# A change to a kernel

A Trainium2 kernel in raw Bass. Each change is traced through the code before it is run; then its result is given, and at the end why.

## The inputs

From the reference program:

~~~python
D_MODEL = 1024
BATCH = 1
SEQ = 256
DEPTH = 1
D_MIX = D_MODEL
RWKV_WIDTH = D_MIX // 2
RWKV_HEAD_DIM = 64
RWKV_HEADS = RWKV_WIDTH // RWKV_HEAD_DIM
DECAY_LORA = 64
ICLR_LORA = 64
GATE_LORA = 128
GLA_V_WIDTH = D_MIX - RWKV_WIDTH
GLA_HEADS = 4
GLA_DV = GLA_V_WIDTH // GLA_HEADS
GLA_DK = GLA_DV // 2
GLA_K_WIDTH = GLA_HEADS * GLA_DK
GLA_GATE_LORA = 16
GLA_TAU = 16.0
GLA_CHUNK = 16
N_GROUPS = 4
EXPERTS_PER_GROUP = 8
N_EXPERTS = N_GROUPS * EXPERTS_PER_GROUP
TOP_K = 2
D_EXPERT = 512
MOE_BLOCK = 128
RMS_EPS = 1e-6
RWKV_GN_EPS = 64e-5
RWKV_SPLITS = (RWKV_WIDTH, RWKV_WIDTH, RWKV_WIDTH, DECAY_LORA, DECAY_LORA, ICLR_LORA, ICLR_LORA, GATE_LORA)
GLA_SPLITS = (GLA_K_WIDTH, GLA_K_WIDTH, GLA_V_WIDTH, GLA_GATE_LORA, GLA_GATE_LORA, GLA_V_WIDTH)
RWKV_COLS = sum(RWKV_SPLITS)
D_IN_PROJ = RWKV_COLS + sum(GLA_SPLITS)
DEPTH_2 = 2
N_EVEN = (DEPTH_2 + 1) // 2
N_ODD = DEPTH_2 // 2
Q_BLOCK = 128
EPS = 1e-6
SB_HEADS = 8
SB_HEAD_DIM = 64
MLA_HEADS = 8
def setup_inputs(seed=0):
    out = dict(first_inputs(seed))
    for name, value in second_inputs(seed + 1).items():
        if name != "x":
            out[name + "_2"] = value
    return out
def setup_inputs(seed=0):
    import zlib
    import numpy as np
    out = dict(_drawn_inputs(seed))
    spreads = {}
    factors = {'rw_ln_b': 4.122,
     'moe_b_coarse': 3.5,
     'moe_b_fine': 3.016,
     'att_q_latent_norm_2': 5.425,
     'att_kv_latent_norm_2': 3.754,
     'att_q_norm_2': 3.385,
     'att_k_norm_2': 4.162,
     'ssm_norm_2': 42.958,
     'ssm_a_re_2': 200.0,
     'dffn_norm_2': 5.68,
     'moe_norm_2': 4.348,
     'ssm_a_im_2': 2.9,
     'ssm_log_dt_2': 2.913,
     'ssm_b_re_2': 2.863,
     'ssm_b_im_2': 3.255,
     'ssm_c_re_2': 2.995,
     'ssm_c_im_2': 2.827}
    for name, (base, spread) in spreads.items():
        noise = np.random.default_rng([zlib.crc32(name.encode()), seed]).standard_normal(out[name].shape)
        drawn = base * np.exp(spread * noise) if base else spread * noise
        out[name] = jnp.asarray(drawn.astype(out[name].dtype))
    for name, factor in factors.items():
        out[name] = (out[name] * factor).astype(out[name].dtype)
    return out
~~~

## The kernel

This version passes the check below. Parts that the changes do not touch are left out, as marked.

~~~python
from contextlib import ExitStack
import numpy as np
import concourse.bass as bass
from concourse import mybir
F32 = mybir.dt.float32
ALU = mybir.AluOpType
ACT = mybir.ActivationFunctionType
AXX = mybir.AxisListType.X
P = 128
T = 256
TT = T // P
D = 1024
KT = D // P
CH = 64
NCH = T // CH
# ... lines 16 to 32 left out
MR, MN, MQK = 32, 64, 96
N_E1, F1 = 32, 512
N_E2, F2 = 8, 3584
FC = 512
# ... lines 37 to 42 stand in the diff
                  ("ln2", 8), ("att", 8), ("qlat", 2), ("kvlat", 1), ("dffn", 8), ("ssm", 8), ("moe", 8),
                  ("sd", 4), ("lre", 16), ("lim", 16), ("ldt", 16)):
    PAR[_name] = (_n, _c)
# ... lines 46 to 54 left out
def constants():
# ... lines 56 to 72 left out
    k["iota"] = np.tile(np.arange(CAP), (P, 1))
# ... lines 74 to 78 left out
    half = MR // 2
# ... lines 80 to 91 left out
class Ring:
    def __init__(self, banks, filled, emptied, stages):
        self.banks, self.filled, self.emptied = banks, filled, emptied
        self.at, n = {}, 0
        for name, count in stages:
            self.at[name] = n
            n += count
        self.total = n
    def bank(self, n):
        return self.banks[n % 4]
    def claim(self, pe, n):
        if n >= 4:
            pe.wait_ge(self.emptied, n - 3)
        return self.banks[n % 4]
    def take(self, eng, n):
        eng.wait_ge(self.filled, n + 1)
        return self.banks[n % 4]
    def landed(self, eng, n):
        eng.wait_ge(self.emptied, n + 1)
class Own:
    def __init__(self, eng, sem):
        self.eng, self.sem, self.n = eng, sem, 0
# ... lines 114 to 117 left out
    def settle(self):
        if self.n:
            self.eng.wait_ge(self.sem, self.n)
def block_kernel(nc, a, out):
    ctx = ExitStack()
    with ctx:
        def sb(name, shape, dt=F32, stack=None):
            return (stack or ctx).enter_context(nc.sbuf_tensor(name, shape, dt))
        def sem(name):
            return ctx.enter_context(nc.semaphore(name))
# ... lines 128 to 130 left out
        x_sb = sb("x_sb", [P, TT, D])
        xn = sb("xn", [P, TT, D])
        hT = sb("hT", [P, KT, T])
        st = sb("st", [P, 96])
        slot = [sb(f"slot{i}", [P, KT, FC]) for i in range(3)]
        def pcol(name, i=0, n=1):
            o = PAR[name][0] + i
            return par[:, o:o + n]
# ... lines 139 to 141 left out
        def cst(name, i=0, n=None):
            o, m = C0[name]
            n = m if n is None else n
            return con[:, o + i * n:o + i * n + n]
        ident = cst("ident")
        psum = [ctx.enter_context(nc.psum_tensor(f"ps{i}", [P, 512], F32)) for i in range(8)]
# ... lines 148 to 183 left out
        AR = sb("AR", [P, 4, TT, 2, P], stack=rw)
# ... lines 185 to 191 left out
        X = sca[:, 0, :].rearrange("p (h c) -> p h c", h=NH)
# ... lines 193 to 198 left out
        S = sb("S", [P, NCH, 4, HD], stack=rw)
# ... lines 200 to 223 left out
        ssm = ExitStack()
        sb("dense_part", [P, 10, T], stack=ssm)
        uT = sb("uT", [P, 4, T], stack=ssm)
# ... lines 227 to 238 left out
        ffn = ExitStack()
        sg = sb("sg", [P, 2, T], stack=ffn)
        hact = sb("hact", [P, 2, 4, T], stack=ffn)
        wr = sb("wr", [P, KT, 48], stack=ffn)
# ... lines 243 to 245 left out
        wexp = sb("wexp", [P, TT, N_E1], stack=ffn)
        msk = sb("msk", [P, TT, N_E1], stack=ffn)
        rank = sb("rank", [P, TT, N_E1], stack=ffn)
        cnt = sb("cnt", [P, 2], stack=ffn)
        over = sb("over", [P, 1], mybir.dt.int32, stack=ffn)
        sel = sb("sel", [P, 2, TT, CAP], stack=ffn)
        selT = sb("selT", [CAP, T], stack=ffn)
        xgT = sb("xgT", [P, 2, KT, CAP], stack=ffn)
        sgx = sb("sgx", [CAP, FC], stack=ffn)
# ... lines 255 to 260 stand in the diff
        lora_in = sem("lora_in")
        up_in = sem("up_in")
        ssm_in = sem("ssm_in")
        router_in = sem("router_in")
        slot_in = [sem(f"slot_in{i}") for i in range(6)]
        v_filled, v_emptied = sem("v_filled"), sem("v_emptied")
        s_filled, s_emptied = sem("s_filled"), sem("s_emptied")
# ... lines 268 to 295 left out
        logit_exp = sem("logit_exp")
        silu_done = sem("silu_done")
        ranked = sem("ranked")
# ... lines 299 to 304 stand in the diff
        s5_h = sem("s5_h")
        y_sum = sem("y_sum")
        y_gelu = sem("y_gelu")
# ... lines 308 to 311 left out
        V = Ring(psum[0:4], v_filled, v_emptied, [
            ("ln1", 4), ("gl_z", 2)]
            + [(f"gl{d}_{n}", c) for d in range(DIRS) for n, c in (("q", 2), ("h", 2), ("y", 2))]
            + [("rw_p", 8), ("kk", 2)]
            + [(f"rw{d}_{n}", c) for d in range(DIRS) for n, c in (("t0", inv_items), ("t1", inv_items), ("s", 2), ("y", 2))]
            + [("bonus", 1), ("gate", 2), ("mixT", 4), ("wout", 4), ("ln2", 4), ("route1", 1), ("rank1", 1),
# ... lines 318 to 320 left out
        S_ = Ring(psum[4:8], s_filled, s_emptied, [
            ("gl_qk", 2), ("gl_v", 2), ("gl_g", 1), ("gl_og", 2), ("gl0_kt", 1), ("gl1_kt", 1),
            ("vt", 2)]
            + [(f"rw{d}_{n}", c) for d in range(DIRS) for n, c in (("lora", 4), ("t0", 8), ("t1", 8))]
            + [("lat", 2), ("sqk", 4), ("sv", 2), ("headsT", 8)]
            + [("pair", 4 * HP)]
            + [("ffn", 4 * NFC), ("glu", 4)])
        class Experts:
            def __init__(self, name, count, nfc, used, last_s, twos=None):
# ... lines 330 to 332 left out
                self.hid_filled, self.hid_emptied = sem(name + "_hid_filled"), sem(name + "_hid_emptied")
                self.out_filled, self.out_emptied = sem(name + "_out_filled"), sem(name + "_out_emptied")
                self.dense_silu = sem(name + "_dense_silu")
                self.x_filled, self.x_emptied = sem(name + "_x_filled"), sem(name + "_x_emptied")
                self.y_filled, self.y_emptied = sem(name + "_y_filled"), sem(name + "_y_emptied")
                self.z_filled, self.z_emptied = sem(name + "_z_filled"), sem(name + "_z_emptied")
                self.silu, self.sel_ready = sem(name + "_silu"), sem(name + "_sel_ready")
                self.sel_weighted = sem(name + "_sel_weighted")
                full = self.items(False, False)
# ... lines 342 to 378 left out
        for u in range(NFC):
            for j in range(3):
                use(f"f{u}_{j}", 3 * (u % 2) + j)
        for n, i in (("s0", 3), ("s1", 4), ("s2", 5)):
            use(n, i)
        moe2_use = list(uses)
# ... lines 385 to 390 stand in the diff
            with eng.If(flag > 1):
                dense(x)
            with eng.Else():
                if x.twos is None:
                    gathered(x)
# ... lines 396 to 406 left out
        def arrived(eng, name):
            i, n = loads[name]
            eng.wait_ge(slot_in[i], 16 * n)
# ... lines 410 to 415 left out
        def _(sp):
            def load(name, src, ring=None, item=None):
                if isinstance(ring, Ring):
                    sp.wait_ge(ring.filled, item + 1)
                elif ring is not None:
                    sp.wait_ge(ring, item)
                i, n = loads[name]
                sp.dma_start(slot[i][:, 0:src.shape[1], 0:src.shape[2]], src).then_inc(slot_in[i], 16)
            sp.dma_start(x_sb[:], a["x"][0].rearrange("(t p) d -> p t d", p=P)).then_inc(x_in, 16)
# ... lines 425 to 443 left out
            def unit(parity, gate, up, down, vwait, swait):
                s = 3 * parity
                if vwait is not None:
                    sp.wait_ge(gu_read, vwait)
                sp.dma_start(slot[s][:], gate.rearrange("(t p) n -> p t n", p=P)).then_inc(slot_in[s], 16)
                sp.dma_start(slot[s + 1][:], up.rearrange("(t p) n -> p t n", p=P)).then_inc(slot_in[s + 1], 16)
                if swait is not None:
                    sp.wait_ge(down_read, swait)
                sp.dma_start(slot[s + 2][:].rearrange("p a b -> p (a b)").rearrange("p (t n) -> p t n", t=4),
                             down.rearrange("(t p) n -> p t n", p=P)).then_inc(slot_in[s + 2], 16)
# ... lines 454 to 457 left out
            def pair_of_units(experts_, free):
                for part in range(3):
                    if free is not None and part != 1:
                        sp.wait_ge(down_read if part else gu_read, free)
                    for m, e in enumerate(experts_):
# ... lines 463 to 465 left out
                        if part == 2:
                            sp.dma_start(o[:].rearrange("p a b -> p (a b)").rearrange("p (t n) -> p t n", t=4),
                                         w.rearrange("(t p) n -> p t n", p=P)).then_inc(slot_in[3 * m + part], 16)
                        else:
                            sp.dma_start(o[:], w.rearrange("(t p) n -> p t n", p=P)).then_inc(slot_in[3 * m + part], 16)
# ... lines 471 to 485 left out
            for u in range(NFC):
                c = slice(u * FC, u * FC + FC)
                if u == 0:
                    vw, sw = None, None
                    sp.wait_ge(s_filled, S_.at["sqk"] + 4)
                elif u == 1:
                    vw, sw = None, None
                    sp.wait_ge(v_filled, V.at["wout2"] + 4)
# ... lines 494 to 498 left out
            load("s0", a["ssm_w_in_2"][0].rearrange("(t p) n -> p t n", p=P), gu_read, N_E1 + NFC - 1)
            glu = a["ssm_w_glu_2"][0].rearrange("(t p) n -> p t n", p=P)
            for n, k in (("s1", 0), ("s2", 1)):
                i, _ = loads[n]
                sp.wait_ge(down_read, N_E1 + NFC - 1)
# ... lines 504 to 522 stand in the diff
        @block.tensor
        def _(pe):
            def mm(o, l, r, start=True, stop=True):
                return nc.tensor.matmul(o, l, r, start=start, stop=stop)
# ... lines 527 to 567 left out
            for d in range(DIRS):
# ... lines 569 to 596 left out
                for e in range(2):
                    b = V.claim(pe, V.at[f"gl{d}_y"] + e)
                    o = 64 * e
                    for t in range(TT):
                        for k in range(2):
                            h, q = 2 * k + e, (2 * t + k) * P
                            for c in range(2):
                                g = 2 * t + c
                                first = g == order[0]
# ... lines 606 to 633 left out
            for d in range(DIRS):
# ... lines 635 to 644 left out
                for t in range(TT):
                    v, s = V.at[f"rw{d}_t{t}"], S_.at[f"rw{d}_t{t}"]
                    tk = slice(t * P, t * P + P)
                    for j in range(3):
                        b = S_.claim(pe, s + j)
                        for k in range(4):
                            src = AR[:, k, t, 0, :] if j == 0 else BKh[:, j - 1, k, tk]
# ... lines 652 to 816 left out
            def gathered(x):
                columns = [(m, slice(m * HALF, m * HALF + HALF)) for m in range(2)] if x.pair else [(0, slice(0, CAP))]
                def hidden(bank, b, half, parity, arrived_):
                    js = (half, 3 + half) if x.pair else (3 * parity + half,)
                    for j, count in zip(js, arrived_):
                        pe.wait_ge(slot_in[j], 16 * count)
                    for q in range(KT):
                        for m, c_ in columns:
                            last = mm(psum[bank % 4][c_, :], xgT[:, b, q, c_], slot[js[m]][:, q, :], q == 0, q == KT - 1)
                    last.then_inc(x.x_filled, 1)
                def gather(n, b, bank):
                    for j in range(2):
                        if n is not None:
                            pe.wait_ge(x.x_emptied, n + j - 3)
                        o = psum[(bank + j) % 4]
                        for k in range(4):
                            c = (4 * j + k) * P
                            for t in range(TT):
                                last = mm(o[:, k * CAP:k * CAP + CAP], xn[:, t, c:c + P], sel[:, b, t, :],
                                          t == 0, t == 1)
                        last.then_inc(x.x_filled, 1)
                def turn_hidden(n, bank, up_item):
                    pe.wait_ge(x.x_emptied, up_item + 1)
                    o = psum[bank % 4]
                    for f in range(4):
                        last = nc.tensor.transpose(o[:, f * CAP:f * CAP + CAP], hsb[:, f * P:f * P + P], ident)
                    last.then_inc(x.x_filled, 1)
                def down_proj(n, c, parity, arrived_, before):
# ... lines 845 to 860 left out
                def scatter(e):
                    pe.wait_ge(x.y_emptied, 2 * e + 4)
                    for j in range(4):
                        pe.wait_ge(x.z_emptied, 4 * e + j + 1)
                        t, c = j // 2, j % 2
                        mm(psum[6 + j % 2][:, :], selT[:, t * P:t * P + P],
                           yacc[:, c * 512:c * 512 + 512]).then_inc(x.z_filled, 1)
# ... lines 868 to 909 left out
                def one_pair(i, k, base, first, last):
# ... lines 911 to 918 left out
                    if not last:
                        pe.wait_ge(x.sel_ready, e + 2)
# ... lines 921 to 925 left out
                    pe.wait_ge(x.x_emptied, base + at["selT"] - 3)
# ... lines 927 to 931 left out
                pe.wait_ge(x.sel_ready, 1)
# ... lines 933 to 939 left out
                up_item = n - len(x.items(False, True)) + x.items(False, True).index(f"up{x.nfc - 1}")
                turn_hidden(n, x.phase(1, False) + len(x.items(False, True)), up_item)
# ... lines 942 to 948 stand in the diff
                mm(b[:, 0:n], cst("before"), msk[:, 0, 0:n])
                mm(b[:, n:2 * n], cst("before"), msk[:, 1, 0:n], True, False)
                mm(b[:, n:2 * n], cst("ones"), msk[:, 0, 0:n], False, True)
                mm(b[:, 2 * n:3 * n], cst("ones"), msk[:, 0, 0:n], True, False)
# ... lines 953 to 959 stand in the diff
            pe.wait_ge(router_in, 16)
            b = V.claim(pe, V.at["route1"])
# ... lines 962 to 968 stand in the diff
            w = arrived(pe, "a3")
            for t in range(TT):
# ... lines 971 to 1021 left out
            for h in range(NH):
# ... lines 1023 to 1047 left out
                for k in range(2):
                    o = 64 * k
                    src = pTt[:, k, :]
# ... lines 1051 to 1100 left out
            for t in range(TT):
                for c in range(2):
                    for r, ring in ((1, S_), (0, V)):
# ... lines 1104 to 1107 left out
                        last.then_inc(ring.filled, 1)
            pe.wait_ge(normed, 6)
            turn(V.at["moe"])
            V.landed(pe, V.at["moe"] + 3)
            pe.wait_ge(router_in, 32)
            b = V.claim(pe, V.at["route2"])
# ... lines 1114 to 1120 stand in the diff
            def f(o, i, func, bias=0.0, scale=1.0, **k):
                return nc.scalar.activation(o, i, func, bias=bias, scale=scale, **k)
            def root(name, o, i):
                act.wait_ge(meansq, ROOTS.index(name) + 1)
# ... lines 1125 to 1138 left out
            for t in range(TT):
                b = S_.take(act, S_.at["gl_og"] + t)
                f(ogs[:, t, :], b[:, :], ACT.Silu).then_inc(S_.emptied, 1)
# ... lines 1142 to 1148 left out
            for d in range(DIRS):
                end = 0 if d else CH - 1
                cend = gc[:, :, :].rearrange("p k (c s) -> p (k c) s", s=CH)[:, :, end]
                flat = gc[:, :, :].rearrange("p a b -> p (a b)")
# ... lines 1153 to 1202 left out
            def dense(x):
                with act.Fori(0, x.count * x.nfc) as i:
                    gates(0, 4 * i, 4, x.hid_filled, x.hid_emptied, x.dense_silu)
            def gathered(x):
# ... lines 1207 to 1267 left out
            f(p16(0), pcol("ldt", 0, 16), ACT.Exp).then_inc(s5_val, 1)
# ... lines 1269 to 1278 left out
            for t in range(TT):
                for c in range(2):
                    n = 2 * t + c
                    b = S_.take(act, S_.at["glu"] + n)
                    if n:
                        V.landed(act, V.at["glu"] + n - 1)
                    f(gsig, b[:, :], ACT.Sigmoid).then_inc(S_.emptied, 1)
            root("moe", st[:, 4:6], st[:, 2:4])
            act.wait_ge(logit_max, 2)
# ... lines 1288 to 1294 stand in the diff
            vec = nc.vector
            def tt(o, x, y, op):
                return vec.tensor_tensor(o, x, y, op)
            def ts(o, x, s1, op0, s2=None, op1=None):
                return vec.tensor_scalar(o, x, s1, s2, op0, op1) if op1 is not None else \
                    vec.tensor_scalar(o, x, s1, None, op0)
            def stt_(o, x, s, y, op0, op1):
                return vec.scalar_tensor_tensor(out=o, in0=x, scalar=s, in1=y, op0=op0, op1=op1)
            def do(ins):
                own(ins)
                own.settle()
            def signal(ins, s, value):
                ins.then_inc(s, 1)
                dve.wait_ge(s, value)
            def flat(x):
                return x.rearrange("p a b -> p (a b)")
            def spread(col, n):
                return col.unsqueeze(2).to_broadcast([col.shape[0], col.shape[1], n])
            def tiled(x, n):
                return x.unsqueeze(1).to_broadcast([x.shape[0], n, x.shape[1]])
            def rooted_(name):
                dve.wait_ge(rooted, ROOTS.index(name) + 1)
            def mean_square(name, i, o, n, eps):
                signal(ts(o, i, 1.0 / n, ALU.mult, eps, ALU.add), meansq, ROOTS.index(name) + 1)
            def norm(name, dst=None):
# ... lines 1320 to 1327 left out
                for t in range(TT):
                    ins = ts((dst or xn)[:, t, :], x_sb[:, t, :], st[:, 6 + t:7 + t], ALU.mult)
# ... lines 1330 to 1364 left out
            for d in range(DIRS):
# ... lines 1366 to 1393 left out
                for i in (1, 2):
                    for k in range(2):
                        c = order[i]
                        ins = stt_(gS[:, order[i + 1], k, :], gS[:, c, k, :], gPc[:, k * NCH + c:k * NCH + c + 1],
# ... lines 1398 to 1609 left out
            for t in range(TT):
# ... lines 1611 to 1616 left out
                do(ts(st[:, 14 + t:15 + t], top[:, t, 0:1], -1.0, ALU.mult))
            signal(ts(st[:, 10:12], st[:, 8:10], -1.0, ALU.mult), logit_max, 1)
            dve.wait_ge(logit_exp, 2)
            do(ts(st[:, 18:20], st[:, 18:20], 1.0, ALU.add))
            do(tt(st[:, 18:20], st[:, 18:20], st[:, 12:14], ALU.mult))
# ... lines 1622 to 1628 stand in the diff
                    dve.wait_ge(vf, n + f + 1)
                    dve.wait_ge(done, silus + f + 1)
# ... lines 1631 to 1636 stand in the diff
                        dve.wait_ge(sf, sn + 2 * t + c + 1)
                        b = S_.bank(sp_ + 2 * t + c)
                        o = x_sb[:, t, c * 512:c * 512 + 512]
                        stt_(o, b[:, :], weight(t), o, ALU.mult, ALU.add).then_inc(se, 1)
                dve.sem_inc(down_read, 1)
# ... lines 1642 to 1651 stand in the diff
            def gathered(x):
                gain = "moe" if x is moe2 else "ln2"
                each = 2 if x.pair else 1
                def choose(e, b):
                    for t in range(TT):
                        for m in range(each):
                            n_ = CAP // each
                            ins = ts(sel[:, b, t, m * n_:m * n_ + n_], cst("iota")[:, 0:n_],
                                     rank[:, t, bass.ds(each * e + m, 1)], ALU.is_equal)
                    ins.then_inc(x.sel_ready, 1)
                def weigh(e, b):
                    dve.wait_ge(x.sel_ready, e + 1)
                    for t in range(TT):
                        for m in range(2):
                            o = sel[:, b, t, m * HALF:m * HALF + HALF]
                            ins = ts(o, o, wexp[:, t, bass.ds(2 * e + m, 1)], ALU.mult)
                    ins.then_inc(x.sel_weighted, 1)
                def take(n):
                    dve.wait_ge(x.x_filled, n + 1)
                def places(n, bank, b):
                    for j in range(2):
                        take(n + j)
                        for k in range(4):
                            c = 4 * j + k
                            ins = ts(xgT[:, b, c, :], psum[(bank + j) % 4][:, k * CAP:k * CAP + CAP], pcol(gain, c),
                                     ALU.mult)
                        ins.then_inc(x.x_emptied, 1)
                def outputs(e):
                    for h in range(2):
                        dve.wait_ge(x.y_filled, 2 * e + h + 1)
                        vec.tensor_copy(yacc[:, h * 512:h * 512 + 512], psum[4 + h][:, :]).then_inc(x.y_emptied, 1)
                    dve.sem_inc(down_read, each)
                def add(e):
                    dve.wait_ge(x.z_emptied, 4 * e + 2)
                    for j in range(4):
                        t, c = j // 2, j % 2
                        dve.wait_ge(x.z_filled, 4 * e + j + 1)
                        o = x_sb[:, t, c * 512:c * 512 + 512]
                        if x.pair:
                            ins = tt(o, psum[6 + j % 2][:, :], o, ALU.add)
                        else:
                            ins = stt_(o, psum[6 + j % 2][:, :], wexp[:, t, bass.ds(e, 1)], o, ALU.mult, ALU.add)
                        ins.then_inc(x.z_emptied, 1)
# ... lines 1695 to 1719 left out
                            vec.tensor_copy(selT[:, :], psum[(ph + at["selT"]) % 4][:, 0:T]).then_inc(x.x_emptied, 1)
                def turn(n, bank):
                    take(n)
                    vec.tensor_copy(hTs[:, :, :].rearrange("p a b -> p (a b)"),
                                    psum[bank % 4][:, :]).then_inc(x.x_emptied, 1)
                def one_pair(i, k, base, first, last):
# ... lines 1726 to 1730 left out
                    dve.wait_ge(x.silu, e + 1)
                    dve.sem_inc(x.x_emptied, 1)
# ... lines 1733 to 1735 left out
                    tt(hsb[:, :], psum[(ph + at["up0"]) % 4][:, :], sgx[:, :], ALU.mult).then_inc(x.x_emptied, 1)
                    dve.sem_inc(gu_read, 2)
# ... lines 1738 to 1742 left out
                    vec.tensor_copy(selT[:, :], psum[(ph + at["selT"]) % 4][:, 0:T]).then_inc(x.x_emptied, 1)
                dve.sem_inc(x.y_emptied, 2)
                dve.sem_inc(x.z_emptied, 2)
# ... lines 1746 to 1754 left out
                vec.tensor_copy(hTs[:, :, :].rearrange("p a b -> p (a b)"),
                                psum[(x.phase(1, False) + len(x.items(False, True))) % 4][:, :]).then_inc(x.x_emptied, 1)
# ... lines 1757 to 1762 stand in the diff
                for t in range(TT):
                    do(ts(msk[:, t, 0:n], lm[:, t, 0:n], top[:, t, 1:2], ALU.is_ge))
# ... lines 1765 to 1775 stand in the diff
            either(dve, moe1, dense, gathered)
            norm("lnf", x_sb)
            signal(tt(x_sb[:, :, :], x_sb[:, :, :], tiled(row("lnf"), TT), ALU.mult), mixed, 3)
# ... lines 1779 to 1796 left out
            for k in range(3):
                j = V.at["lat"] + k // 2
                b = V.take(dve, j)
                ins = ts(latT[:, k, :], b[:, (k % 2) * T:(k % 2) * T + T],
                         pcol("qlat", k) if k < 2 else pcol("kvlat"), ALU.mult)
                if k:
                    ins.then_inc(V.emptied, 1)
# ... lines 1804 to 1867 left out
                signal(tt(edge(lf), edge(lf), tiled(cst("before"), 2), ALU.mult), fails, h + 1)
# ... lines 1869 to 1886 left out
                signal(tt(edge(wT), edge(wT), tiled(cst("before"), 2), ALU.mult), w_ready, h + 1)
# ... lines 1888 to 2032 left out
            for t in range(TT):
                do(vec.max(top[:, t, :], lm[:, t, 0:8]))
                do(ts(st[:, 14 + t:15 + t], top[:, t, 0:1], -1.0, ALU.mult))
            signal(vec.memset(st[:, 92:93], 0.0), logit_max, 2)
            dve.wait_ge(logit_exp, 4)
            do(ts(st[:, 18:20], st[:, 18:20], 1.0, ALU.add))
            do(vec.reciprocal(st[:, 20:22], st[:, 18:20]))
# ... lines 2040 to 2046 stand in the diff
        "ssm_w_glu_2", "moe_router_2", "moe_w_gate_2", "moe_w_up_2", "moe_w_down_2"]
def layout(x):
    col = lambda v: v.reshape(-1, P).T
# ... lines 2050 to 2092 left out
~~~

## The check

Each version is built for the chip and then run in the instruction-level simulator with its race detector on. The run must end, and the outputs must be finite and agree with the reference within bounds. A version can fail by a data race, a semaphore race, a deadlock, NaN or inf, wrong values, a read of memory that it has not written, or a refusal by the build. The simulator fills memory that was never written with NaN and refuses most reads of bytes that still belong to an earlier tile.

## Change 1, to the kernel above

~~~diff
--- before.py
+++ after.py
@@ -37,6 +37,8 @@
 NFC = F2 // FC
 CAP = P
 HALF = CAP // 2
+FULL = 3
+UNITS = N_E2 * NFC
 PAR = {}
 _n = 0
 for _name, _c in (("ln1", 8), ("mu", 15), ("w0", 8), ("a0", 8), ("k_k", 4), ("k_a", 4), ("r_k", 4), ("gb", 4),
@@ -255,6 +257,16 @@
         hsb = sb("hsb", [CAP, FC], stack=ffn)
         hTs = sb("hTs", [P, 4, CAP], stack=ffn)
         yacc = sb("yacc", [CAP, D], stack=ffn)
+        xgh = sb("xgh", [P, 2, KT, HALF], stack=ffn)
+        selh = sb("selh", [P, 2, TT, CAP], stack=ffn)
+        selTh = sb("selTh", [CAP, T], stack=ffn)
+        yacch = sb("yacch", [CAP, FC], stack=ffn)
+        hTh = hTs[:, :, :].rearrange("p a b -> p (a b)")[:, 0:4 * HALF].rearrange("p (a b) -> p a b", a=4)
+        rank_o = sb("rank_o", [P, TT, N_E2], stack=ffn)
+        wexp_o = sb("wexp_o", [P, TT, N_E2], stack=ffn)
+        cnt8 = sb("cnt8", [P, 4, N_E2], stack=ffn)
+        hot = sb("hot", [P, 2, N_E2, N_E2], stack=ffn)
+        lineup = sb("lineup", [P, N_E2], mybir.dt.int32, stack=ffn)
         ffn.close()
         misc_in = sem("misc_in")
         x_in = sem("x_in")
@@ -299,6 +311,7 @@
         route_known = sem("route_known")
         gu_read = sem("gu_read")
         down_read = sem("down_read")
+        gate_read = sem("gate_read")
         s5_arg = sem("s5_arg")
         s5_val = sem("s5_val")
         s5_mat = sem("s5_mat")
@@ -385,6 +398,53 @@
         moe1_twos = Experts("twos", N_E1 // 2, 1, moe1_use, S_.at["rw1_t1"] + 7)
         moe1 = Experts("moe1", N_E1, 1, moe1_use, S_.at["rw1_t1"] + 7, moe1_twos)
         moe2 = Experts("moe2", N_E2, NFC, moe2_use, S_.at["glu"] + 3)
+        class Mixed:
+            def __init__(self):
+                self.filled, self.emptied = sem("mixed_filled"), sem("mixed_emptied")
+                self.gate_filled, self.silu = sem("mixed_gate_filled"), sem("mixed_silu")
+                self.sel_ready = sem("mixed_sel_ready")
+                self.y_filled, self.y_emptied = sem("mixed_y_filled"), sem("mixed_y_emptied")
+                self.yh_filled, self.yh_emptied = sem("mixed_yh_filled"), sem("mixed_yh_emptied")
+                full = [(k, c) for k in range(FULL) for c in range(NFC)]
+                half = [(k, c) for k in range(FULL, N_E2) for c in range(NFC)]
+                self.seq = []
+                for n in range(UNITS):
+                    lot = full if (n + 1) * FULL // N_E2 > n * FULL // N_E2 else half
+                    self.seq.append(lot.pop(0))
+                self.at = {u: n for n, u in enumerate(self.seq)}
+                self.chosen = sorted(range(N_E2), key=self.first)
+                stages = []
+                for k in self.gathers(-1):
+                    stages.append((("x", k), self.banks_of(k)))
+                for n in range(UNITS + 1):
+                    if n:
+                        stages.append((("hT", n - 1), 1))
+                    if n < UNITS:
+                        stages.append((("hid", n), 1))
+                    stages += [(("z", k), 4) for k in self.scatters(n)]
+                    stages += [(("x", k), self.banks_of(k)) for k in self.gathers(n)]
+                    stages += [(("selT", k), 1) for k in self.turns(n)]
+                stages += [(("z", k), 4) for k in self.scatters(UNITS + 1)]
+                self.ring = Ring(psum[0:4], self.filled, self.emptied, stages)
+            def full(self, k):
+                return k < FULL
+            def banks_of(self, k):
+                return 2 if self.full(k) else 1
+            def first(self, k):
+                return self.at[k, 0]
+            def ends(self, n):
+                return n >= 0 and self.seq[n][1] == NFC - 1
+            def gathers(self, n):
+                return [k for k in self.chosen if max(self.first(k) - 2, -1) == n]
+            def turns(self, n):
+                return [k for k in range(N_E2) if self.at[k, 2] == n]
+            def scatters(self, n):
+                return [k for k in range(N_E2) if self.at[k, NFC - 1] + 2 == n]
+            def lane(self, k):
+                return k if self.full(k) else k - FULL
+            def gates_before(self, n):
+                return sum(self.full(k) for k, _ in self.seq[:n])
+        mix2 = Mixed()
         def either(eng, x, dense, gathered):
             eng.wait_ge(route_known, 1 if x is moe1 else 2)
             flag = eng.value_load(over[0:1, 0:1], min_val=0, max_val=2)
@@ -504,19 +564,26 @@
                 sp.dma_start(slot[i][:].rearrange("p a b -> p (a b)").rearrange("p (t n) -> p t n", t=4),
                              glu[:, :, k * D:k * D + D]).then_inc(slot_in[i], 16)
             g2_, u2_, d2_ = a["moe_w_gate_2"][0], a["moe_w_up_2"][0], a["moe_w_down_2"][0]
-            unit(0, g2_[0][:, 0:FC], u2_[0][:, 0:FC], d2_[0][0:FC, :], N_E1 + NFC, N_E1 + NFC)
-            sp.wait_ge(v_emptied, V.at["glu"] + 4)
-            sp.wait_ge(s_filled, S_.at["glu"] + 4)
-            unit(1, g2_[0][:, FC:2 * FC], u2_[0][:, FC:2 * FC], d2_[0][FC:2 * FC, :], None, None)
+            sp.wait_ge(v_filled, V.at["ssm"] + 4)
             sp.dma_start(wr[:, :, 0:8], a["moe_router_2"][0].rearrange("(t p) n -> p t n", p=P)).then_inc(router_in, 16)
-            with sp.Fori(1, N_E2 * NFC // 2) as i:
-                for s in range(2):
-                    n = 2 * i + s
-                    e, c = n // NFC, (n % NFC) * FC
-                    unit(s, g2_[bass.ds(e, 1), :, bass.ds(c, FC)].rearrange("o k n -> (o k) n"),
-                         u2_[bass.ds(e, 1), :, bass.ds(c, FC)].rearrange("o k n -> (o k) n"),
-                         d2_[bass.ds(e, 1), bass.ds(c, FC), :].rearrange("o k n -> (o k) n"),
-                         N_E1 + NFC + n - 1, N_E1 + NFC + n - 1)
+            sp.wait_ge(route_known, 2)
+            expert_of = {}
+            for n, (k, c) in enumerate(mix2.seq):
+                if c == 0:
+                    expert_of[k] = sp.value_load(lineup[0:1, k:k + 1], min_val=0, max_val=N_E2 - 1)
+                e, cols, s = bass.ds(expert_of[k], 1), slice(c * FC, c * FC + FC), 3 * (n % 2)
+                if n >= 2:
+                    sp.wait_ge(gate_read, n - 1)
+                sp.dma_start(slot[s][:], g2_[e, :, cols].rearrange("o (t p) n -> p (o t) n", p=P)
+                             ).then_inc(slot_in[s], 16)
+                if n >= 2:
+                    sp.wait_ge(gu_read, N_E1 + NFC + n - 1)
+                sp.dma_start(slot[s + 1][:], u2_[e, :, cols].rearrange("o (t p) n -> p (o t) n", p=P)
+                             ).then_inc(slot_in[s + 1], 16)
+                if n >= 2:
+                    sp.wait_ge(down_read, N_E1 + NFC + n - 1)
+                sp.dma_start(slot[s + 2][:].rearrange("p a b -> p (a b)").rearrange("p (t n) -> p t n", t=4),
+                             d2_[e, cols, :].rearrange("o (t p) n -> p (o t) n", p=P)).then_inc(slot_in[s + 2], 16)
             sp.wait_ge(out_ready, 1)
             sp.dma_start(out[0].rearrange("(t p) d -> p t d", p=P), x_sb[:]).then_inc(out_done, 16)
             sp.wait_ge(out_done, 16)
@@ -942,7 +1009,129 @@
                 i = x.count // 2 - 1
                 down_proj(n, x.nfc - 1, (x.nfc + x.nfc - 1) % 2, loaded(i, 1, x.nfc - 1, 2), x.count - 1)
                 scatter(x.count - 1)
-            def experts(x, rank_item):
+            def packed(x):
+                m, ring = mix2, mix2.ring
+                def gather(k):
+                    lane, b = m.lane(k), m.lane(k) % 2
+                    pe.wait_ge(m.sel_ready, m.chosen.index(k) + 1)
+                    src, width = (sel, CAP) if m.full(k) else (selh, HALF)
+                    per = FC // width
+                    for j in range(m.banks_of(k)):
+                        o = ring.claim(pe, ring.at["x", k] + j)
+                        for q in range(per):
+                            c = (per * j + q) * P
+                            for t in range(TT):
+                                last = mm(o[:, q * width:q * width + width], xn[:, t, c:c + P],
+                                          src[:, b, t, 0:width], t == 0, t == 1)
+                        last.then_inc(ring.filled, 1)
+                def weights(n, j):
+                    s = 3 * (n % 2) + j
+                    pe.wait_ge(slot_in[s], 16 * (x.used[s] + n // 2 + 1))
+                    return slot[s]
+                def hidden(n, part):
+                    k, c = m.seq[n]
+                    b = m.lane(k) % 2
+                    if part == 0 and c == 0:
+                        ring.landed(pe, ring.at["x", k] + m.banks_of(k) - 1)
+                    if m.full(k):
+                        w = weights(n, part)
+                        if part == 0:
+                            if m.gates_before(n):
+                                pe.wait_ge(m.silu, max(i for i in range(n) if m.full(m.seq[i][0])) + 1)
+                            o = psum[7]
+                        else:
+                            o = ring.claim(pe, ring.at["hid", n])
+                        for q in range(KT):
+                            last = mm(o[:, :], xgT[:, b, q, :], w[:, q, :], q == 0, q == KT - 1)
+                        last.then_inc(ring.filled if part else m.gate_filled, 1)
+                        return
+                    if part == 0:
+                        o = ring.claim(pe, ring.at["hid", n])
+                        weights(n, 0)
+                        weights(n, 1)
+                    else:
+                        o = ring.bank(ring.at["hid", n])
+                    s = 3 * (n % 2)
+                    for q in range(4 * part, 4 * part + 4):
+                        for h in range(2):
+                            last = mm(o[64 * h:64 * h + 64, :], xgh[:, b, q, :], slot[s + h][:, q, :],
+                                      q == 0, q == KT - 1)
+                    if part:
+                        last.then_inc(ring.filled, 1)
+                def turn_hidden(n):
+                    ring.landed(pe, ring.at["hid", n])
+                    o = ring.claim(pe, ring.at["hT", n])
+                    w = CAP if m.full(m.seq[n][0]) else HALF
+                    for f in range(4):
+                        last = nc.tensor.transpose(o[:, f * w:f * w + w], hsb[0:w, f * P:f * P + P], ident[0:w, 0:w])
+                    last.then_inc(ring.filled, 1)
+                def down_proj(n):
+                    k, c = m.seq[n]
+                    w = weights(n, 2)[:].rearrange("p a b -> p (a b)").rearrange("p (t n) -> p t n", t=4)
+                    ring.landed(pe, ring.at["hT", n])
+                    lane = m.lane(k)
+                    if m.full(k):
+                        if c == 0 and lane:
+                            pe.wait_ge(m.y_emptied, 2 * lane)
+                        for h in range(2):
+                            for f in range(4):
+                                last = mm(psum[4 + h][:, :], hTs[:, f, :], w[:, f, h * 512:h * 512 + 512],
+                                          c == 0 and f == 0, c == NFC - 1 and f == 3)
+                            if c == NFC - 1:
+                                last.then_inc(m.y_filled, 1)
+                    else:
+                        if c == 0 and lane:
+                            pe.wait_ge(m.yh_emptied, lane)
+                        for f in range(4):
+                            for h in range(2):
+                                last = mm(psum[6][64 * h:64 * h + 64, :], hTh[:, f, :],
+                                          w[:, f, h * 512:h * 512 + 512],
+                                          c == 0 and f == 0, c == NFC - 1 and f == 3)
+                        if c == NFC - 1:
+                            last.then_inc(m.yh_filled, 1)
+                    if c < NFC - 1:
+                        last.then_inc(down_read, 1)
+                def scatter(k):
+                    if m.full(k):
+                        pe.wait_ge(m.y_emptied, 2 * m.lane(k) + 2)
+                    else:
+                        pe.wait_ge(m.yh_emptied, m.lane(k) + 1)
+                    ring.landed(pe, ring.at["selT", k])
+                    for j in range(4):
+                        t, c = j // 2, j % 2
+                        o = ring.claim(pe, ring.at["z", k] + j)
+                        if m.full(k):
+                            last = mm(o[:, :], selT[:, t * P:t * P + P], yacc[:, c * 512:c * 512 + 512])
+                        else:
+                            r = slice(64 * c, 64 * c + 64)
+                            last = mm(o[:, :], selTh[r, t * P:t * P + P], yacch[r, :])
+                        last.then_inc(ring.filled, 1)
+                def turn_choice(k):
+                    o = ring.claim(pe, ring.at["selT", k])
+                    for t in range(TT):
+                        last = nc.tensor.transpose(o[:, t * P:t * P + P],
+                                                   (sel if m.full(k) else selh)[:, m.lane(k) % 2, t, :], ident)
+                    last.then_inc(ring.filled, 1)
+                for k in m.gathers(-1):
+                    gather(k)
+                for n in range(UNITS + 1):
+                    if n < UNITS:
+                        hidden(n, 0)
+                    if n:
+                        turn_hidden(n - 1)
+                    if n < UNITS:
+                        hidden(n, 1)
+                    if n:
+                        down_proj(n - 1)
+                    for k in m.scatters(n):
+                        scatter(k)
+                    for k in m.gathers(n):
+                        gather(k)
+                    for k in m.turns(n):
+                        turn_choice(k)
+                for k in m.scatters(UNITS + 1):
+                    scatter(k)
+            def experts(x, rank_item, sparse):
                 pe.wait_ge(ranked, 1 if x is moe1 else 2)
                 b = V.claim(pe, rank_item)
                 n = x.count
@@ -953,7 +1142,7 @@
                 mm(b[:, 2 * n:3 * n], cst("ones"), msk[:, 1, 0:n], False, True).then_inc(V.filled, 1)
                 V.landed(pe, rank_item)
                 S_.landed(pe, x.last_s)
-                either(pe, x, dense, gathered)
+                either(pe, x, dense, sparse)
             pe.wait_ge(normed, 2)
             turn(V.at["ln2"])
             V.landed(pe, V.at["ln2"] + 3)
@@ -962,7 +1151,7 @@
             for t in range(TT):
                 last = project(b[:, t * 36:t * 36 + 36], wr, t, 0, 36)
             last.then_inc(V.filled, 1)
-            experts(moe1, V.at["rank1"])
+            experts(moe1, V.at["rank1"], gathered)
             pe.wait_ge(normed, 3)
             turn(V.at["att"])
             V.landed(pe, V.at["att"] + 3)
@@ -1114,7 +1303,7 @@
             for t in range(TT):
                 last = project(b[:, t * 8:t * 8 + 8], wr, t, 0, 8)
             last.then_inc(V.filled, 1)
-            experts(moe2, V.at["rank2"])
+            experts(moe2, V.at["rank2"], packed)
         @block.scalar
         def _(act):
             own = Own(act, act_own)
@@ -1288,7 +1477,19 @@
             for t in range(TT):
                 f(wexp[:, t, 0:8], lm[:, t, 0:8], ACT.Exp, bias=st[:, 14 + t:15 + t])
                 f(st[:, 18 + t:19 + t], top[:, t, 1:2], ACT.Exp, bias=st[:, 14 + t:15 + t]).then_inc(logit_exp, 1)
-            either(act, moe2, dense, gathered)
+            def packed(x):
+                m, ring = mix2, mix2.ring
+                for n, (k, c) in enumerate(m.seq):
+                    if m.full(k):
+                        act.wait_ge(m.gate_filled, m.gates_before(n) + 1)
+                        src, rows_ = psum[7], slice(0, CAP)
+                    else:
+                        src, rows_ = ring.take(act, ring.at["hid", n]), slice(0, HALF)
+                    act.sem_inc(gate_read, 1)
+                    if n:
+                        ring.landed(act, ring.at["hid", n - 1])
+                    f(sgx[rows_, :], src[rows_, :], ACT.Silu).then_inc(m.silu, 1)
+            either(act, moe2, dense, packed)
         @block.vector
         def _(dve):
             own = Own(dve, dve_own)
@@ -1622,7 +1823,7 @@
             do(vec.reciprocal(st[:, 20:22], st[:, 18:20]))
             for t in range(TT):
                 top_two(0, 32, t, True)
-            def unit(hid, out_, n, sn, credit, silus, parity, weight):
+            def unit(hid, out_, n, sn, credit, silus, parity, weight, both=False):
                 vf, ve, vp, done = hid
                 sf, se, sp_ = out_
                 for f in range(4):
@@ -1631,6 +1832,8 @@
                     b = V.bank(vp + f)
                     tt(hact[:, parity, f, :], b[:, T:2 * T], sg[:, f % 2, :], ALU.mult).then_inc(ve, 1)
                 dve.sem_inc(gu_read, 1)
+                if both:
+                    dve.sem_inc(gate_read, 1)
                 dve.wait_ge(se, sn + credit)
                 for t in range(TT):
                     for c in range(2):
@@ -1642,10 +1845,15 @@
             def dense(x):
                 dve.sem_inc(x.hid_emptied, 4)
                 dve.sem_inc(x.out_emptied, 4)
+                if x is moe2:
+                    for u, (k, c) in enumerate(mix2.seq):
+                        unit((x.hid_filled, x.hid_emptied, 0, x.dense_silu), (x.out_filled, x.out_emptied, 0),
+                             4 * u, 4 * u, 4, 4 * u, u % 2, lambda t: wexp_o[:, t, k:k + 1], True)
+                    dve.wait_ge(x.out_emptied, 4 + 4 * UNITS)
+                    return
                 with dve.Fori(0, x.count * x.nfc // 2) as i:
                     for s in range(2):
-                        u = 2 * i + s
-                        e = u // x.nfc if x.nfc > 1 else u
+                        e = u = 2 * i + s
                         unit((x.hid_filled, x.hid_emptied, 0, x.dense_silu), (x.out_filled, x.out_emptied, 0),
                              4 * u, 4 * u, 4, 4 * u, s, lambda t: wexp[:, t, bass.ds(e, 1)])
                 dve.wait_ge(x.out_emptied, 4 + 4 * x.count * x.nfc)
@@ -1757,6 +1965,100 @@
                 outputs(x.count - 1)
                 add(x.count - 1)
                 dve.wait_ge(x.z_emptied, 4 * x.count + 2)
+            def packed(x):
+                m, ring = mix2, mix2.ring
+                def choose(k):
+                    dst, width, copies = (sel, CAP, 1) if m.full(k) else (selh, HALF, 2)
+                    for t in range(TT):
+                        for i in range(copies):
+                            ins = ts(dst[:, m.lane(k) % 2, t, i * width:i * width + width], cst("iota")[:, 0:width],
+                                     rank_o[:, t, k:k + 1], ALU.is_equal)
+                    ins.then_inc(m.sel_ready, 1)
+                def places(k):
+                    dst, width = (xgT, CAP) if m.full(k) else (xgh, HALF)
+                    per = FC // width
+                    for j in range(m.banks_of(k)):
+                        b = ring.take(dve, ring.at["x", k] + j)
+                        tt(dst[:, m.lane(k) % 2, per * j:per * j + per, :], b[:, :].rearrange("p (q c) -> p q c", q=per),
+                           spread(pcol("moe", per * j, per), width), ALU.mult).then_inc(ring.emptied, 1)
+                def turned_hidden(n):
+                    b = ring.take(dve, ring.at["hT", n])
+                    if m.full(m.seq[n][0]):
+                        vec.tensor_copy(flat(hTs[:, :, :]), b[:, :]).then_inc(ring.emptied, 1)
+                    else:
+                        vec.tensor_copy(flat(hTh), b[:, 0:4 * HALF]).then_inc(ring.emptied, 1)
+                def gated(n):
+                    b = ring.take(dve, ring.at["hid", n])
+                    dve.wait_ge(m.silu, n + 1)
+                    if m.full(m.seq[n][0]):
+                        tt(hsb[:, :], b[:, :], sgx[:, :], ALU.mult).then_inc(ring.emptied, 1)
+                    else:
+                        tt(hsb[0:HALF, :], b[HALF:CAP, :], sgx[0:HALF, :], ALU.mult).then_inc(ring.emptied, 1)
+                    dve.sem_inc(gu_read, 1)
+                def outputs(n):
+                    k, c = m.seq[n]
+                    if m.full(k):
+                        for h in range(2):
+                            dve.wait_ge(m.y_filled, 2 * m.lane(k) + h + 1)
+                            vec.tensor_copy(yacc[:, h * 512:h * 512 + 512], psum[4 + h][:, :]).then_inc(m.y_emptied, 1)
+                    else:
+                        dve.wait_ge(m.yh_filled, m.lane(k) + 1)
+                        vec.tensor_copy(yacch[:, :], psum[6][:, :]).then_inc(m.yh_emptied, 1)
+                    dve.sem_inc(down_read, 1)
+                def add(k):
+                    for j in range(4):
+                        t, c = j // 2, j % 2
+                        b = ring.take(dve, ring.at["z", k] + j)
+                        o = x_sb[:, t, c * 512:c * 512 + 512]
+                        stt_(o, b[:, :], wexp_o[:, t, k:k + 1], o, ALU.mult, ALU.add).then_inc(ring.emptied, 1)
+                def turned_choice(k):
+                    b = ring.take(dve, ring.at["selT", k])
+                    vec.tensor_copy((selT if m.full(k) else selTh)[:, :], b[:, 0:T]).then_inc(ring.emptied, 1)
+                for k in m.gathers(-1):
+                    choose(k)
+                for k in m.gathers(-1):
+                    places(k)
+                for n in range(UNITS + 1):
+                    for k in m.gathers(n):
+                        choose(k)
+                    if n:
+                        turned_hidden(n - 1)
+                    if n < UNITS:
+                        gated(n)
+                    if m.ends(n - 1):
+                        outputs(n - 1)
+                    for k in m.scatters(n):
+                        add(k)
+                    for k in m.gathers(n):
+                        places(k)
+                    for k in m.turns(n):
+                        turned_choice(k)
+                for k in m.scatters(UNITS + 1):
+                    add(k)
+                ring.landed(dve, ring.total - 1)
+            def in_order(b):
+                n = N_E2
+                iota = cst("iota")[:, 0:n]
+                key, pos, spare = cnt8[:, 1, :], cnt8[:, 2, :], cnt8[:, 3, :]
+                do(vec.tensor_copy(cnt8[:, 0, :], b[:, 2 * n:3 * n]))
+                do(stt_(key, cnt8[:, 0, :], float(n), iota, ALU.mult, ALU.subtract))
+                do(tt(hot[:, 0], tiled(key, n), spread(key, n), ALU.is_gt))
+                do(vec.tensor_reduce(pos, hot[:, 0], AXX, ALU.add))
+                do(tt(hot[:, 0], tiled(pos, n), spread(iota, n), ALU.is_equal))
+                own(tt(hot[:, 1], hot[:, 0], tiled(iota, n), ALU.mult))
+                own(ts(spare, cnt8[:, 0, :], HALF + 0.5, ALU.is_ge))
+                own.settle()
+                own(vec.tensor_reduce(key, hot[:, 1], AXX, ALU.add))
+                own(vec.tensor_reduce(cnt[:, 1:2], spare, AXX, ALU.add))
+                own.settle()
+                own(vec.tensor_copy(lineup[:, :], key))
+                do(ts(cnt[:, 1:2], cnt[:, 1:2], FULL + 0.5, ALU.is_ge, 2.0, ALU.mult))
+            def by_order():
+                n = N_E2
+                for src, dst in ((rank, rank_o), (wexp, wexp_o)):
+                    for t in range(TT):
+                        do(tt(hot[:, 1], hot[:, 0], tiled(src[:, t, 0:n], n), ALU.mult))
+                        do(vec.tensor_reduce(dst[:, t, :], hot[:, 1], AXX, ALU.add))
             def ranks(k, x, item):
                 n = x.count
                 own.settle()
@@ -1765,11 +2067,18 @@
                 signal(vec.memset(st[:, 92:93], 0.0), ranked, k)
                 b = V.take(dve, item)
                 own(vec.tensor_reduce(cnt[:, 0:1], b[:, 2 * n:3 * n], AXX, ALU.max))
+                if x is moe2:
+                    in_order(b)
                 stt_(rank[:, :, 0:n], b[:, 0:2 * n].rearrange("p (t e) -> p t e", t=TT), 1.0, msk[:, :, 0:n],
                      ALU.add, ALU.mult).then_inc(V.emptied, 1)
                 V.landed(dve, item)
                 own.settle()
                 do(ts(rank[:, :, 0:n], rank[:, :, 0:n], -1.0, ALU.add))
+                if x is moe2:
+                    do(ts(cnt[:, 0:1], cnt[:, 0:1], CAP + 0.5, ALU.is_ge))
+                    signal(stt_(over[:, :], cnt[:, 0:1], 2.0, cnt[:, 1:2], ALU.mult, ALU.max), route_known, k)
+                    by_order()
+                    return
                 do(ts(cnt[:, 1:2], cnt[:, 0:1], HALF + 0.5, ALU.is_ge))
                 signal(stt_(over[:, :], cnt[:, 0:1], CAP + 0.5, cnt[:, 1:2], ALU.is_ge, ALU.add), route_known, k)
             ranks(1, moe1, V.at["rank1"])
@@ -2040,7 +2349,7 @@
             for t in range(TT):
                 top_two(0, 8, t, True)
             ranks(2, moe2, V.at["rank2"])
-            either(dve, moe2, dense, gathered)
+            either(dve, moe2, dense, packed)
             vec.memset(st[:, 92:93], 0.0).then_inc(out_ready, 1)
 _RAW = ["x", "w_in", "rw_g2", "w_out", "moe_w_gate", "moe_w_up", "moe_w_down", "att_w_in_2", "att_w_q_up_2",
         "att_w_kv_up_2", "att_w_out_2", "dffn_w_gate_2", "dffn_w_up_2", "dffn_w_down_2", "ssm_w_in_2",
~~~

### Trace

1. Hunks in order.
 - Constants: FULL=3, UNITS=56.
 - ffn stack: xgh, selh, selTh, yacch, rank_o, wexp_o, cnt8, hot and lineup; hTh is a view of hTs.
 - New semaphore gate_read.
 - Class Mixed: a ring over psum[0:4], nine semaphores, the unit order `seq`.
 - SP: the router load into `wr[:, :, 0:8]` moves earlier. The expert loads become 56 unrolled units that wait on route_known, gate_read, gu_read and down_read.
 - PE, ACT and DVE: `packed`, using psum[4..7] and the ring.
 - DVE dense: unrolled over `mix2.seq`, with wexp_o.
 - DVE ranks: `in_order`, `by_order`, new flag arithmetic.

2. Unit order. `(n+1)*3//8 > n*3//8` makes n=2, 5, 7 full in each eight. That gives 21 full and 35 half units, which equals 3*7 and 5*7, so both lots empty exactly. `first(3)`=0, `first(0)`=2, and half expert 4 starts at the eighth half unit, n=11. gathers(-1) holds k with first-2 <= -1, which is k=3 alone; expert 0 has max(0,-1)=0 and is gathered in iteration 0.

3. Do ring items fill and empty in stage order? Stages per n are hT(n-1), hid(n), z, x, selT. PE issues turn_hidden(n-1), hidden(n,1), scatter, gather, turn_choice. DVE runs turned_hidden, gated, add, places, turned_choice. For a half unit PE claims hid(n) before hT(n-1), but the fill increment comes with part 1, after the transposes. Its claim needs only item hid-4 emptied, which lies before hT. The orders agree.

4. Can the three engines block each other? Before n=0 PE gathers expert 3 after sel_ready 1, and DVE chose first. ACT takes hid 0 and raises silu 1; DVE gated(0) then empties it. At a middle full unit, n=2, PE fills psum[7] after no earlier full unit, and at n=5 it waits silu 3, which ACT raises at n=2. At n=56 only hT 55 and its down projection remain, then scatters(57). No cycle appears.

5. down_read has two incrementers: PE for c<6, DVE in `outputs` for c=6. Can PE's increment for unit n-1 precede DVE's for n-2? `down_proj(n-1)` first waits `ring.landed(pe, ring.at["hT", n])`, emptied by DVE in iteration n, while the DVE increment for n-2 sits in iteration n-1. The other direction is held by y_filled or yh_filled. The counts are therefore ordered, and unit n's wait N_E1+NFC+n-1 means units 0..n-2 were read.

6. gate_read: ACT increments after gate_filled or hid filled, so the gate slot has been read; in dense DVE does it through `both`. Wait value n-1 covers units 0..n-2. Slot counts: `16 * (x.used[s] + n // 2 + 1)` matches one load per parity.

7. Buffers. hsb is rewritten by gated(n) after hid(n) is filled, which follows transposes of n-1 on PE. hTs is rewritten after hT(n-1) is filled, which follows down_proj(n-2). The Trainium skill states that matmuls complete in program order, so these close. selTh for the next half expert is turned at least three units after the last one's end, and the scatter sits at +2.

8. Operands. The half hidden writes columns 0-63 and 64-127 of one bank, different quadrants, so each start flag clears only its own bits, as the Trainium skill's PSUM page describes the zero region. The half scatter uses row tiles at partitions 0 and 64, but adjacent z items are in different ring banks. `tt(hsb[0:HALF, :], b[HALF:CAP, :], sgx[0:HALF, :], ...)` has one PSUM input and one SBUF input, so the two-SBUF quadrant hazard is not in play.

9. in_order. key=8*count-index is distinct per expert; pos counts larger keys; hot[i,b] marks expert b at place i; lineup is the sum of index by place. Each dependent step settles. cnt[:,1] becomes 2 when more than three experts exceed 64, and `over` is the max with the over-128 test. lineup is written before route_known 2, which SP awaits before value_load. Values stay in 0..7.

10. Dense: 56 units with `wexp_o[:, t, k:k+1]`, called inside the same trip, so the lambda sees the right k. `return` follows the final wait. This closes.

11. The moved router load. Before, `wr` was written after `sp.wait_ge(v_emptied, V.at["glu"] + 4)` and the matching s_filled wait, which is the end of the state-space block. Now the only new wait is `sp.wait_ge(v_filled, V.at["ssm"] + 4)`. Which point is that? `turn(V.at["moe"])` with `V.landed(pe, V.at["moe"] + 3)` and the ln2 and att twins show that a norm's stage is its four-item transpose of xn. "ssm" is among the norm names, so this value marks the start of the state-space block. The lines of that turn are left out.

12. Whose bytes does `wr` occupy then? The ssm stack begins `sb("dense_part", [P, 10, T], stack=ssm)` and then `uT = sb("uT", [P, 4, T], stack=ssm)`. The ffn stack begins sg [P,2,T], hact [P,2,4,T], then `wr [P, KT, 48]`. dense_part is 10*256*4=10240 bytes; sg plus hact is 2048+8192=10240 bytes. If both stacks open at the same base, wr (1536 bytes) lies on the first 1536 of uT's 4096 bytes. The placeholder's only sense is that the two stacks overlap while sg and hact must survive. The lines that close ssm are left out, but `ffn.close()` shows the pattern.

13. Is uT live after the ssm turn? It holds the 512-wide input of the block, four tiles by 256 tokens, produced from slot "s0" after the turn; its writer is in left-out lines. The DMA writes 8 of every 48 floats across uT[:,0,:] and half of uT[:,1,:]. No printed line makes a uT writer or reader wait for router_in; the only waiter is PE's `pe.wait_ge(router_in, 32)` before route2. A DMA is ordered by the waits that its issuer passes before it and through its completion semaphore; neither orders this load with `uT`, so its write and the uT accesses are unordered. Whichever lands last, one can be spoiled: uT receives router weights, or wr receives u values.

14. Does another wait on SP delay the load? The preceding glu loads wait on down_read at N_E1+NFC-1 and after, which belongs to the dense feed-forward block before. They do not reach the end of the state-space block. The old glu+4 waits are removed and nothing replaces them for wr. The expert slots are still covered by route_known 2; wr is not.

15. Weighing. The packed schedule, the counts and the sort hold up. The one fault is the early router load over uT, independent of which expert branch runs; it is an unordered DMA write against engine accesses, so the race detector should speak before the values are compared. Doubt remains over the left-out ssm lines. The forecast is a data race.

Verdict before the run: it fails with a data race (chance of passing: 24 in 100).

### Result

The version failed with a data race.

~~~text
RaceCondition: Single-core race (core 0)
WRITE(uT) without proper synchronization with prior op WRITE(wr) that updates router_in to 32, but this WRITE only waited on router_in >= 16. The prior op is SDMA packets on HWDGE queue of SP (qSPDynamicHW) engines 0,1,2,3,4,5,6,7,8,9,10,11,12,13,14,15 (#149 on engine 0).
Prior Instruction I-167 :  SP DMACopy wait:S[v_filled]>=299 out=[dt.float32@wr_set:[[384, 128], [48, 8], [1, 8]]] in=[dt.float32@in_moe_router_2_set:[[8, 128], [1024, 8], [1, 8]]] queue=qSPDynamicHW mode=Copy oob_is_err=True cce_op=AluOpType.bypass single_packet=False ant_dge_precooked=True  update:S[router_in]+=16
Current Instruction I-11179 : DVE TensorCopy wait:S[v_filled]>=300 out=[dt.float32@uT_set:[[1024, 128], [1, 512]]] in=[dt.float32@ps3_set:[[512, 128], [1, 512]]]  update:S[v_emptied]++1
~~~

## Trying a fix

Steps 11 to 14 found it: I-167 loads `wr` after `v_filled` 299, while I-11179, DVE's copy into `uT` at 300, waited only on `router_in` 16. The repair can hold the load until the state-space block ends; the removed `glu` waits mark that point.

~~~diff
--- before.py
+++ after.py
@@ -565,5 +565,6 @@
                              glu[:, :, k * D:k * D + D]).then_inc(slot_in[i], 16)
             g2_, u2_, d2_ = a["moe_w_gate_2"][0], a["moe_w_up_2"][0], a["moe_w_down_2"][0]
-            sp.wait_ge(v_filled, V.at["ssm"] + 4)
+            sp.wait_ge(v_emptied, V.at["glu"] + 4)
+            sp.wait_ge(s_filled, S_.at["glu"] + 4)
             sp.dma_start(wr[:, :, 0:8], a["moe_router_2"][0].rearrange("(t p) n -> p t n", p=P)).then_inc(router_in, 16)
             sp.wait_ge(route_known, 2)
~~~

With both `glu` waits back, the load into `wr` follows the block that uses `uT`, as in the passing kernel. Neither wait depends on `router_in` 32, so no cycle should form, and expert loads still wait for `route_known` 2. The main risk is a fault in the packed branch that the early race hid: its counters, buffers and ordering arithmetic had not been reached. Rechecking those printed lines found none. Chance of passing: 80 in 100.

The patched version passed the check.

The run confirms that the two restored waits cure the overlap by order; the check still watches both buffers, and the patched version was not run on a chip. That uT's last use falls before those waits rests on left-out lines, which the passing run bears out. The patch gives up only the load's overlap with the state-space block. Which branch of `either` ran is not printed, so the pass alone does not prove the packed path.

## Why change 1 failed

By the DMA page of the Trainium skill, only the full completion count shows that a DMA's data has landed; its start, too, must follow the last use by a compute engine of the bytes it overwrites. Before the change, the two waits ahead of the second expert unit also stood ahead of the router load and gave that order. On a chip, router values can land in the live buffer, or the copy can overwrite weights that route2 later reads.

The trace in hindsight. The real cause was reached, in steps 11 to 13.

Four side remarks are false. Step 8 calls the two halves "columns 0-63 and 64-127 of one bank"; `o[64 * h:64 * h + 64, :]` names partitions, though the quadrants do differ as it says. Step 4: "At n=56 only hT 55 and its down projection remain, then scatters(57)". Unit 54 is the last half unit, expert 7's c=6, so `m.scatters(56)` is [7] and its scatter also runs there. Step 14: "wait on down_read at N_E1+NFC-1 and after". Both trips of the printed loop wait for that one value. Step 13: "the only waiter is PE's `pe.wait_ge(router_in, 32)` before route2". PE also has `pe.wait_ge(router_in, 16)` before route1; that count is reached without the moved load, so the race stands.

Step 12's shared base and step 13's account of when `uT` is written rested on left-out lines. The message shows that the buffers overlap and names one writer, a DVE TensorCopy from `ps3`. The patched version ran the sort of step 9 in the simulator; it supports the packed path of steps 3 to 8 only if that branch of `either` was taken.

To carry over. When a DMA load is moved earlier, find which other buffers occupied its destination bytes, and check that every use of those buffers is ordered either before the load starts or after the last read of what it loaded. Order with the load's own consumer is not enough.
